# A change to a kernel

A Trainium2 kernel in Tile for eight cores. Each change is traced through the code before it is run; then its result is given, and at the end why.

## The inputs

From the reference program:

~~~python
D_MODEL = 2048
BATCH = 1
SEQ = 256
DEPTH = 2
GRID_W = 64
POOL_WINDOWS = (2, 4, 8, 16)
POOL_GROUPS = 4
POOL_GROUP_W = D_MODEL // 16
POOL_W = POOL_GROUPS * POOL_GROUP_W
ATT_HEAD_DIM = 128
ATT_HEADS = (D_MODEL - POOL_W) // ATT_HEAD_DIM
ATT_KV_HEADS = 4
ATT_GROUP = ATT_HEADS // ATT_KV_HEADS
Q_W = ATT_HEADS * ATT_HEAD_DIM
KV_W = ATT_KV_HEADS * ATT_HEAD_DIM
Q_BLOCK = 128
ROPE_THETA = 10000.0
AB_IN_W = POOL_W + Q_W + 2 * KV_W
AB_OUT_W = POOL_W + Q_W
MLSTM_HEADS = 8
MLSTM_HEAD_DIM = D_MODEL // MLSTM_HEADS
MLSTM_W = MLSTM_HEADS * MLSTM_HEAD_DIM
MLSTM_CHUNK = 64
C_IN_W = 4 * MLSTM_W + 4 * MLSTM_HEADS
FORGET_BIAS = 3.0
D_FF = 5632
CONV_WIDTH = 3
NORM_EPS = 1e-6
kernel_name = "hybrid_pool_gqa_mlstm_convffn_encoder"
_drawn_inputs = setup_float32
def setup_float32(seed: int = 0) -> dict:
    key = jax.random.key(0)
    ks = jax.random.split(key, 20)
    n_even = (DEPTH + 1) // 2
    n_odd = DEPTH // 2
    f32 = jnp.float32
    def dense(k, shape, fan_in):
        return jax.random.normal(k, shape, f32) * (fan_in ** -0.5)
    def gain(k, shape):
        return 1.0 + 0.02 * jax.random.normal(k, shape, f32)
    x = jax.random.normal(ks[0], (BATCH, SEQ, D_MODEL), f32)
    norm_mix = gain(ks[1], (DEPTH, D_MODEL))
    norm_ffn = gain(ks[2], (DEPTH, D_MODEL))
    w_in_ab = dense(ks[3], (n_even, D_MODEL, AB_IN_W), D_MODEL)
    pool_w = dense(ks[4], (n_even, POOL_GROUPS, POOL_GROUP_W, POOL_GROUP_W), POOL_GROUP_W)
    pool_scale = gain(ks[5], (n_even, POOL_W))
    q_norm = gain(ks[6], (n_even, ATT_HEAD_DIM))
    k_norm = gain(ks[7], (n_even, ATT_HEAD_DIM))
    w_out_ab = dense(ks[8], (n_even, AB_OUT_W, D_MODEL), AB_OUT_W)
    w_in_c = dense(ks[9], (n_odd, D_MODEL, C_IN_W), D_MODEL)
    gate_base = jnp.array([0.0, FORGET_BIAS, 0.0, FORGET_BIAS], f32)[None, :, None]
    b_gate_c = (gate_base + 0.1 * jax.random.normal(ks[10], (n_odd, 4, MLSTM_HEADS), f32)).reshape(
        n_odd, 4 * MLSTM_HEADS
    )
    h_norm_c = gain(ks[11], (n_odd, MLSTM_W))
    w_out_c = dense(ks[12], (n_odd, MLSTM_W, D_MODEL), MLSTM_W)
    w_up = dense(ks[13], (DEPTH, D_MODEL, 2 * D_FF), D_MODEL)
    conv_w = dense(ks[14], (DEPTH, CONV_WIDTH, 2 * D_FF), CONV_WIDTH)
    conv_b = 0.02 * jax.random.normal(ks[15], (DEPTH, 2 * D_FF), f32)
    w_down = dense(ks[16], (DEPTH, D_FF, D_MODEL), D_FF)
    return {
        "x": x,
        "norm_mix": norm_mix,
        "norm_ffn": norm_ffn,
        "w_in_ab": w_in_ab,
        "pool_w": pool_w,
        "pool_scale": pool_scale,
        "q_norm": q_norm,
        "k_norm": k_norm,
        "w_out_ab": w_out_ab,
        "w_in_c": w_in_c,
        "b_gate_c": b_gate_c,
        "h_norm_c": h_norm_c,
        "w_out_c": w_out_c,
        "w_up": w_up,
        "conv_w": conv_w,
        "conv_b": conv_b,
        "w_down": w_down,
    }
def setup_float32(seed=0):
    import zlib
    import numpy as np
    out = dict(_drawn_inputs(seed))
    spreads = {}
    factors = {'pool_scale': 4.151,
     'q_norm': 8.0,
     'k_norm': 8.0,
     'h_norm_c': 23.05,
     'norm_ffn': 3.138,
     'conv_b': 3.208}
    for name, (base, spread) in spreads.items():
        noise = np.random.default_rng([zlib.crc32(name.encode()), seed]).standard_normal(out[name].shape)
        drawn = base * np.exp(spread * noise) if base else spread * noise
        out[name] = jnp.asarray(drawn.astype(out[name].dtype))
    for name, factor in factors.items():
        out[name] = (out[name] * factor).astype(out[name].dtype)
    return out
def setup_inputs():
    return {k: jnp.asarray(v).astype(jnp.bfloat16) for k, v in setup_float32(0).items()}
~~~

## The kernel

This version passes the check below.

~~~python
import numpy as np
import ml_dtypes
import concourse.bass as bass
import concourse.tile as tile
from concourse import mybir
BF = mybir.dt.bfloat16
F32 = mybir.dt.float32
AF = mybir.ActivationFunctionType
OP = mybir.AluOpType
AX = mybir.AxisListType
ALL = ("core_a", "core_b", "hbm")
GROUPS = [list(range(8))]
S = 256
D = 2048
FS = 704
EPS = 1e-6
BIG = 1e30
DOWN = (((0, 0, 127), (1, 0, 129)), ((0, 0, 127), (1, 0, 65), (1, 65, 64)))
NT = (127, 129)
PIECES = ((0, 1, 2), (10,), (3, 4))
CHUNKS = ((0,), (1, 2))
def input_shard_spec():
    return {
        "w_out_ab": (None, None, ALL),
        "w_out_c": (None, None, ALL),
        "w_down": (None, None, ALL),
    }
def _tables():
    half, quarter = 64, 32
    inv = (1.0 / (np.float32(10000.0) ** (np.arange(0, half, 2, dtype=np.float32) / np.float32(half)))).astype(np.float32)
    t = np.arange(S)
    row = (t // 64).astype(np.float32)
    col = (t % 64).astype(np.float32)
    ar, ac = row[:, None] * inv[None], col[:, None] * inv[None]
    ang = np.concatenate([ar, ar, ac, ac], -1).astype(np.float32)
    cos, sin = np.cos(ang), np.sin(ang)
    sgn = np.ones((1, 128), np.float32)
    sgn[:, 0:32] = -1
    sgn[:, 64:96] = -1
    sins = sin * sgn
    rope = np.stack([cos.reshape(2, 128, 128), sins.reshape(2, 128, 128)], 0)
    rope = rope.transpose(2, 0, 1, 3).reshape(128, 512)
    i = np.arange(128)
    low = (i[:, None] <= i[None]).astype(np.float32)
    common = np.concatenate(
        [
            low,
            low.T,
            (1 - low) * BIG,
            (1 - low.T) * BIG,
        ],
        1,
    ).astype(np.float32)
    percore = np.zeros((8, 128, 10), np.float32)
    eye = np.zeros((8, 128, 128), ml_dtypes.bfloat16)
    ag = np.zeros((8, 2, 128, 256), ml_dtypes.bfloat16)
    for r in range(8):
        percore[r, :, r] = 1
        b = r % 2
        percore[r, :, 8] = b
        percore[r, :, 9] = 1 - b
        eye[r] = np.eye(128) * (1 - b)
        if b:
            w = (2, 4, 8, 16)[r // 2]
            m = np.zeros((S, S), np.float64)
            for tt in range(S):
                lo, hi = max(tt - w // 2, 0), min(tt + w // 2, S)
                m[lo:hi, tt] += 1.0 / (hi - lo)
                m[tt, tt] -= 1.0
            ag[r] = m.reshape(2, 128, 256)
    return rope.astype(np.float32), common, percore, eye, ag
def kernel(tc, ins, outs):
    nc = tc.nc
    V, A, G, T = nc.vector, nc.scalar, nc.gpsimd, nc.tensor
    out = outs[0]
    rope_np, common_np, percore_np, eyep_np, ag_np = _tables()
    d_rope = nc.inline_tensor(rope_np, name="c_rope")
    d_common = nc.inline_tensor(common_np, name="c_common")
    d_percore = nc.inline_tensor(percore_np.reshape(8 * 128, 10), name="c_percore")
    d_eyep = nc.inline_tensor(eyep_np.reshape(8 * 128, 128), name="c_eyep")
    d_ag = nc.inline_tensor(ag_np.reshape(8 * 256, 256), name="c_ag")
    d_idb = nc.inline_tensor(np.eye(128, dtype=ml_dtypes.bfloat16), name="c_idb")
    d_idf = nc.inline_tensor(np.eye(128, dtype=np.float32), name="c_idf")
    spid = nc.sync.partition_id()
    from contextlib import ExitStack
    es = ExitStack()
    es.enter_context(tc.manual_schedule(engines={mybir.EngineType.PE, mybir.EngineType.Pool, mybir.EngineType.DVE, mybir.EngineType.Activation}))
    sb = es.enter_context(tc.sbuf_pool(name="sb", bufs=1))
    pp = es.enter_context(tc.psum_pool(name="pp", bufs=8))
    def st(shape, dt=F32, name=None, **k):
        return sb.tile(shape, dt, name=name, **k)
    b_gath = [st([128, 8, 2, 128], BF, f"gath{c}") for c in range(2)]
    b_xa = [[st([128, 8, 1, 128], BF, f"xa{c}{m}") for m in range(2)] for c in range(2)]
    b_xm = st([128, 8, 2, 256], BF, "xm")
    b_sa = [[st([128, 8], F32, f"sa{l}{c}") for c in range(2)] for l in range(2)]
    b_sam = st([128, 8, 2], F32, "sam")
    b_al = [
        [st([128, 4, NT[c]] if p_[0] == 10 else [128, 8, len(p_), NT[c]], BF, f"al{i}{c}") for i, p_ in enumerate(PIECES)]
        for c in range(2)
    ]
    cc = es.enter_context(
        tc.collective(
            replica_groups=GROUPS,
            shared_outs=[t[:] for t in (*b_gath, *b_xa[0], *b_xa[1], b_xm, *b_sa[0], *b_sa[1], b_sam, *b_al[0], *b_al[1])],
            sems=34,
        )
    )
    sems = iter(cc.sems)
    def send(dst, src, pat="R p a f -> S p R a f", **sizes):
        sem = next(sems)
        kw = dict(sizes=sizes) if sizes else {}
        inc = cc.remote_dma_broadcast_einops(dst, src, remote_sem=sem, repeat=pat, **kw)
        cc.wait_inc(sem, inc, acquire=[dst])
    es0 = ExitStack()
    s0 = es0.enter_context(tc.sbuf_pool(name="s0", bufs=1))
    def s0t(shape, dt=F32, name=None, tag=None):
        return s0.tile(shape, dt, name=name, **(dict(tag=tag) if tag else {}))
    def ps(shape, dt=F32, name="ps"):
        return pp.tile(shape, dt, name=name, tag="ps")
    stream, small, window = [], [], [3]
    gated = []
    def pump(n, after):
        for k in range(min(n, len(gated))):
            wload(*gated.pop(0), after=after if k == 0 else None)
    def wload(dst, src, after=None):
        ins_ = nc.sync.dma_start(out=dst, in_=src)
        inst = getattr(ins_, "ins", ins_)
        stream.append(inst)
        if len(stream) > 16 + window[0]:
            tc.add_manual_dep(
                inst,
                stream[-1 - window[0]].name,
                mybir.DependencyInfo(mybir.DependencyClass.Sync, mybir.DependencyReason.DATA),
                reason="stream window",
            )
        if after is not None:
            tc.add_manual_dep(
                inst,
                getattr(after, "ins", after).name,
                mybir.DependencyInfo(mybir.DependencyClass.Sync, mybir.DependencyReason.DATA),
                reason="exchange first",
            )
        for _ in range(min(2 if len(small) > 8 else 1, len(small))):
            o_, i_ = small.pop(0)
            sm = nc.sync.dma_start(out=o_, in_=i_)
            if len(stream) > 32:
                tc.add_manual_dep(
                    getattr(sm, "ins", sm),
                    stream[-1 - window[0]].name,
                    mybir.DependencyInfo(mybir.DependencyClass.Sync, mybir.DependencyReason.DATA),
                    reason="stream window",
                )
    onesb = st([128, 128], BF, "onesb")
    V.memset(onesb[:], 1.0)
    onesf = st([128, 128], F32, "onesf")
    V.memset(onesf[:], 1.0)
    mhalf = st([128, 8], F32, "mhalf")
    V.memset(mhalf[:], -0.5)
    def rsqrt(o, i, n):
        G.tensor_tensor(o, i, mhalf[:, 0:n], OP.pow)
    def warm(n):
        p = ps([128, 128], name="warm")
        for i in range(n):
            T.matmul(p[:], lhsT=onesb[:], rhs=onesb[:], start=i == 0, stop=i == n - 1)
    idb = st([128, 128], BF, "idb")
    idf = st([128, 128], F32, "idf")
    x_sb = [s0t([128, 2, 1024], BF, f"x_sb{h}", tag=f"x_sb{h}") for h in range(2)]
    stg0 = s0t([16, 128], BF, "stg0")
    A.dma_start(out=stg0[:], in_=ins["norm_mix"][0, :].rearrange("(k p) -> k p", p=128))
    A.dma_start(out=idb[:], in_=d_idb[:, :])
    def load_x(i):
        nc.sync.dma_start(
            out=x_sb[i // 2][:, :, 512 * (i % 2) : 512 * (i % 2) + 512],
            in_=ins["x"][0, :, 512 * i : 512 * i + 512].rearrange("(t p) d -> p t d", p=128),
        )
    load_x(0)
    j_s = spid // 2
    b_s = spid % 2
    wab = ins["w_in_ab"]
    c0 = 512 + j_s * 384 + b_s * 256
    c1 = (1 - b_s) * (512 + j_s * 384 + 128) + b_s * (j_s * 128)
    ck = 2048 + j_s * 128
    cv_ = 2560 + j_s * 128
    cols = [nc.sync.snap(c) for c in (ck, cv_, c0, c1)]
    def sload(dst, src):
        small.append((dst, src))
    rowv = st([1, 544], BF, "rowv")
    sload(rowv[:, 0:128], ins["q_norm"][0:1, :])
    sload(rowv[:, 128:256], ins["k_norm"][0:1, :])
    rope = s0t([128, 2, 2, 128], F32, "rope")
    sload(rope[:].rearrange("p a b c -> p (a b c)"), d_rope[:, :])
    sload(idf[:], d_idf[:, :])
    pc = st([128, 10], F32, "pc")
    sload(pc[:], d_percore[bass.ds(spid * 128, 128), :])
    agm = s0t([128, 2, 256], BF, "agm")
    sload(agm[:], d_ag[bass.ds(spid * 256, 256), :].rearrange("(a p) t -> p a t", p=128))
    eyep = s0t([128, 128], BF, "eyep")
    sload(eyep[:], d_eyep[bass.ds(spid * 128, 128), :])
    pw = s0t([128, 128], BF, "pw")
    sload(pw[:], ins["pool_w"][0, bass.ds(j_s, 1), :, :].rearrange("a c d -> (a c) d"))
    x_own = st([128, 2, 256], BF, "x_own")
    sload(x_own[:], ins["x"][0, :, bass.ds(spid * 256, 256)].rearrange("(a p) d -> p a d", p=128))
    stg1 = st([7, 128], BF, "stg1")
    stgc = [st([11, 4, 128], BF, f"stgc{l}") for l in range(2)]
    gpid = nc.gpsimd.partition_id()
    for l in (-1, 0, 1):
        src = ins["norm_mix"][1, bass.ds(gpid * 256, 256)] if l < 0 else ins["norm_ffn"][l, bass.ds(gpid * 256, 256)]
        G.dma_start(out=stg1[2 + 2 * l : 4 + 2 * l, :], in_=src.rearrange("(m p) -> m p", p=128))
    gj = nc.gpsimd.snap(gpid // 2 * 128)
    G.dma_start(out=stg1[6:7, :], in_=ins["pool_scale"][0:1, bass.ds(gj, 128)])
    w_ab = st([128, 16, 512], BF, "w_ab", tag="w16")
    hold, small[:] = list(small), []
    for n in range(16):
        kg, i = (n // 2) % 4, n % 2 + 2 * (n // 8)
        wload(
            w_ab[:, 4 * kg : 4 * kg + 4, 128 * i : 128 * i + 128],
            wab[0, 512 * kg : 512 * kg + 512, bass.ds(cols[i], 128)].rearrange("(k p) c -> p k c", p=128),
        )
        if n in (1, 3, 5):
            load_x(1 + n // 2)
        if n == 3:
            small.extend(hold[:2])
        if n == 8:
            small.extend(hold[2:4])
    gofs = nc.sync.snap(spid * FS)
    vofs = nc.sync.snap(spid * FS + 5632)
    def load_conv(l):
        gofs, vofs = nc.gpsimd.snap(gpid * FS), nc.gpsimd.snap(gpid * FS + 5632)
        def sload(o_, i_):
            G.dma_start(out=o_, in_=i_)
        for gv, o in enumerate((gofs, vofs)):
            t5, h = slice(5 * gv, 5 * gv + 5), slice(64 * gv, 64 * gv + 64)
            cw, cb = ins["conv_w"], ins["conv_b"]
            sload(stgc[l][t5, 0:3, :], cw[l, :, bass.ds(o, 640)].rearrange("j (t c) -> t j c", c=128))
            sload(stgc[l][10:11, 0:3, h], cw[l, :, bass.ds(o + 640, 64)].rearrange("j (t c) -> t j c", t=1))
            sload(stgc[l][t5, 3, :], cb[l, bass.ds(o, 640)].rearrange("(t c) -> t c", c=128))
            sload(stgc[l][10:11, 3, h], cb[l, bass.ds(o + 640, 64)].rearrange("(t c) -> t c", t=1))
    small.extend(hold[4:])
    sload(rowv[:, 256:288], ins["b_gate_c"][0:1, :])
    load_conv(0)
    load_conv(1)
    wo0 = st([128, 16, 256], BF, "wo0", tag="wo")
    for j in range(4):
        wload(
            wo0[:, 4 * j : 4 * j + 3, :],
            ins["w_out_ab"][0, 128 * (4 + 3 * j) : 128 * (7 + 3 * j), :].rearrange("(k p) c -> p k c", p=128),
        )
    wload(
        wo0[:].rearrange("p (j t) c -> p j t c", t=4)[:, :, 3, :],
        ins["w_out_ab"][0, 0:512, :].rearrange("(k p) c -> p k c", p=128),
    )
    def load_up(l, ch, free=99):
        a, n = ((0, 384), (384, 320))[ch]
        w = st([128, 16, 2, n], BF, f"wup{ch}", tag=f"wup{ch}")
        for kg in range(4):
            for o in (gofs, vofs):
                o_ = nc.sync.snap(o + a)
                ld = (
                    w[:, 4 * kg : 4 * kg + 4, int(o is vofs), :],
                    ins["w_up"][l, 512 * kg : 512 * kg + 512, bass.ds(o_, n)].rearrange("(k p) c -> p k c", p=128),
                )
                if free > 0:
                    wload(*ld)
                else:
                    gated.append(ld)
                free -= 1
        return w
    def load_down(l):
        w = st([128, 8, 5, 256], BF, "wdn", tag="wdn")
        wr = st([128, 4, 256], BF, "wdr", tag="wdr")
        rows = ins["w_down"][l, :, :].rearrange("(r q) c -> r q c", q=FS)
        for r in range(8):
            sload(wr[16 * r : 16 * r + 16, :, :], rows[r, 640:704, :].rearrange("(p a) c -> p a c", a=4))
        for r in range(8):
            wload(w[:, r, :, :], rows[r, 0:640, :].rearrange("(t p) c -> p t c", p=128))
        return w, wr
    window[0] = 4
    wup0 = [load_up(0, 0, 6), load_up(0, 1, 0)]
    A.preload_act_table_set("exp_and_others")
    warm(24)
    p = ps([128, 16], BF, name="g0")
    T.transpose(p[:], stg0[:], idb[0:16, 0:16])
    g0 = st([128, 16], F32, "g0")
    V.tensor_copy(g0[:], p[:])
    xh = s0t([128, 16, 256], BF, "xh")
    xl = s0t([128, 16, 256], BF, "xl")
    def x_T(dg):
        p = ps([128, 2, 256], BF, name="xT")
        for i in range(2):
            o = 128 * ((2 * dg + i) % 8)
            for tt in range(2):
                T.transpose(p[:, i, 128 * tt : 128 * tt + 128], x_sb[dg // 4][:, tt, o : o + 128], idb[:])
        for i in range(2):
            dt = 2 * dg + i
            A.activation(xh[:, dt, :], p[:, i, :], AF.Identity, scale=g0[:, dt : dt + 1])
        for i in range(2):
            dt = 2 * dg + i
            V.scalar_tensor_tensor(xl[:, dt, :], p[:, i, :], g0[:, dt : dt + 1], xh[:, dt, :], OP.mult, OP.subtract)
    ssx = s0t([128, 2, 2], F32, "ssx")
    junk = s0t([128, 1024], BF, "junk", tag="junk")
    msx = s0t([128, 2], F32, "msx")
    rx = s0t([128, 2], F32, "rx")
    msxe = s0t([128, 2], F32, "msxe")
    pkv = [ps([128, 256], name=f"kv{tt}") for tt in range(2)]
    pq = [ps([128, 256], name=f"q{tt}") for tt in range(2)]
    def inproj(k, tt, q):
        sl = slice(128 * tt, 128 * tt + 128)
        p, o, n = (pq[tt], 256, 256) if q else (pkv[tt], 0, 128)
        hi = dict(lhsT=xh[:, k, sl], rhs=w_ab[:, k, o : o + 256], skip_group_check=True)
        lo = dict(lhsT=xl[:, k, sl], rhs=w_ab[:, k, o : o + n], skip_group_check=True)
        if k < 15:
            T.matmul(p[:], start=k == 0, stop=False, **hi)
        T.matmul(p[:, 0:n], start=False, stop=False, **lo)
        if k == 15:
            T.matmul(p[:], start=False, stop=True, **hi)
    rowb = st([128, 256], F32, "rowb")
    prow = ps([128, 256], name="rowb")
    x_T(0)
    x_T(1)
    warm(8)
    for dg in range(8):
        if dg in (1, 3, 4, 5):
            x_T(dg + 2)
        if dg == 6:
            T.matmul(prow[:], lhsT=onesb[0:1, :], rhs=rowv[:, 0:256], start=True, stop=True)
            V.tensor_copy(rowb[:], prow[:])
        for k in (2 * dg, 2 * dg + 1):
            for tt in range(2):
                inproj(k, tt, 0)
        if dg in (0, 2):
            x_T(dg + 2)
    def x_squares(h):
        for tt in range(2):
            A.activation(junk[:], x_sb[h][:, tt, :], AF.Square, accum_out=ssx[:, h, tt : tt + 1])
    x_squares(0)
    cosg = s0t([128, 2, 3, 128], F32, "cosg")
    sing = s0t([128, 2, 3, 128], F32, "sing")
    sc = 128.0**-0.5
    def rope_tables(u):
        for tt in range(2):
            gr = rowb[:, 0:128] if u < 2 else rowb[:, 128:256]
            f = 1.0 if u < 2 else sc
            V.scalar_tensor_tensor(cosg[:, tt, u, :], rope[:, 0, tt, :], f, gr, OP.mult, OP.mult)
            for a in range(2):
                V.scalar_tensor_tensor(
                    sing[:, tt, u, :].rearrange("p (h a c) -> p h a c", h=2, a=2)[:, :, a, :],
                    rope[:, 1, tt, :].rearrange("p (h a c) -> p h a c", h=2, a=2)[:, :, a, :],
                    f,
                    gr.rearrange("p (h a c) -> p h a c", h=2, a=2)[:, :, 1 - a, :],
                    OP.mult,
                    OP.mult,
                )
    def x_stat():
        V.tensor_tensor(msx[:], ssx[:, 0, :], ssx[:, 1, :], OP.add)
        V.tensor_scalar(msx[:], msx[:], 1.0 / D, EPS, OP.mult, OP.add)
        rsqrt(rx[:], msx[:], 2)
        V.tensor_scalar(msxe[:], msx[:], EPS, None, OP.mult)
    qT = s0t([128, 2, 256], F32, "qT")
    kT = s0t([128, 256], F32, "kT")
    uv = s0t([128, 2, 2, 128], BF, "uv")
    rq = s0t([128, 2, 3], F32, "rq")
    jk = s0t([128, 128], BF, "jk")
    def vw(z):
        return z.rearrange("p (u a c) -> p u a c", a=2, c=32)
    class Rope:
        def __init__(self, tt, us, src):
            self.tt, self.u0, self.n, self.src = tt, us[0], len(us), src
            n = self.n
            self.ssq = s0t([128, n], F32, f"ssq{tt}{n}")
            self.t1 = s0t([128, n, 128], F32, f"t1{tt}{n}")
            self.t2 = s0t([128, n, 128], F32, f"t2{tt}{n}")
        def squares(self):
            for u in range(self.n):
                A.activation(jk[:], self.src[:, 128 * u : 128 * u + 128], AF.Square, accum_out=self.ssq[:, u : u + 1])
        def mul1(self):
            V.tensor_tensor(
                self.t1[:].rearrange("p u c -> p (u c)"), self.src[:, 0 : 128 * self.n],
                cosg[:, self.tt, self.u0 : self.u0 + self.n].rearrange("p u c -> p (u c)"), OP.mult,
            )
        def mul2(self):
            for a in range(2):
                V.tensor_tensor(
                    vw(self.t2[:].rearrange("p u c -> p (u c)"))[:, :, a, :],
                    vw(self.src[:, 0 : 128 * self.n])[:, :, 1 - a, :],
                    vw(sing[:, self.tt, self.u0 : self.u0 + self.n].rearrange("p u c -> p (u c)"))[:, :, a, :],
                    OP.mult,
                )
            V.tensor_tensor(self.t1[:], self.t1[:], self.t2[:], OP.add)
        def rms(self):
            V.tensor_scalar(self.ssq[:], self.ssq[:], 1.0 / 128, msxe[:, self.tt : self.tt + 1], OP.mult, OP.add)
            rsqrt(rq[:, self.tt, self.u0 : self.u0 + self.n], self.ssq[:], self.n)
    def k_T():
        rk = [Rope(tt, (2,), pkv[tt]) for tt in range(2)]
        for r in rk:
            r.squares()
        x_squares(1)
        for r in rk:
            r.mul1()
            r.mul2()
        rope_tables(0)
        x_stat()
        for r in rk:
            r.rms()
        for tt in range(2):
            A.activation(uv[:, tt, 1, :], pkv[tt][:, 128:256], AF.Identity, scale=rx[:, tt : tt + 1])
        rope_tables(1)
        for tt in range(2):
            V.tensor_scalar(rk[tt].t1[:, 0, :], rk[tt].t1[:, 0, :], rq[:, tt, 2:3], None, OP.mult)
        return [r.t1 for r in rk]
    pkT = [None]
    def kT_pe(t1k):
        pkT[0] = ps([128, 2, 128], name="kT")
        for tt in range(2):
            T.transpose(pkT[0][:, tt, :], t1k[tt][:, 0, :], idf[:])
    def kT_out():
        V.tensor_copy(kT[:], pkT[0][:].rearrange("p t c -> p (t c)"))
    def q_T(tt, t1):
        pt_ = []
        for u in (1, 0):
            pt_.append(ps([128, 128], name="qT"))
            T.transpose(pt_[-1][:], t1[:, u, :], idf[:])
        V.tensor_copy(qT[:, 1, 128 * tt : 128 * tt + 128], pt_[0][:])
        A.activation(qT[:, 0, 128 * tt : 128 * tt + 128], pt_[1][:], AF.Copy)
    psc = [None, None]
    def scores(tq):
        psc[tq] = [None, None]
        for h in (1, 0):
            p = psc[tq][h] = ps([128, 256], name="scores")
            T.matmul(p[:], lhsT=qT[:, h, 128 * tq : 128 * tq + 128], rhs=kT[:], start=True, stop=True)
    rope_tables(2)
    t1k = k_T()
    for k in range(8):
        for tt in range(2):
            inproj(k, tt, 1)
    for k in range(8, 16):
        inproj(k, 0, 1)
    kT_pe(t1k)
    for k in range(8, 13):
        inproj(k, 1, 1)
    rq0, rq1 = (Rope(tt, (0, 1), pq[tt]) for tt in range(2))
    w2 = s0t([128, 128], BF, "w2")
    rq0.mul1()
    rq0.mul2()
    rq0.squares()
    kT_out()
    q_T(0, rq0.t1)
    rq0.rms()
    for k in range(13, 16):
        inproj(k, 1, 1)
    rq1.mul1()
    rq1.mul2()
    rq1.squares()
    A.activation(uv[:, 0, 0, :], pq[0][:, 128:256], AF.Identity, scale=rx[:, 0:1])
    scores(0)
    po = [ps([128, 128], name="poolatt") for _ in range(2)]
    def pool_mm(tq):
        for s_ in range(2):
            T.matmul(po[tq][:], lhsT=uv[:, s_, 0, :], rhs=agm[:, s_, 128 * tq : 128 * tq + 128], start=s_ == 0, stop=False)
    att_all = b_gath
    att = [st([128, 2, 128], BF, f"att{c}") for c in range(2)]
    mx = s0t([128, 2, 2], F32, "mx")
    nm = s0t([128, 2, 2], F32, "nm")
    sm = s0t([128, 2, 2], F32, "sm")
    rs = s0t([128, 2, 2], F32, "rs")
    P = [[s0t([128, 256], BF, f"P{tq}{h}") for h in range(2)] for tq in range(2)]
    PT = [[s0t([128, 2, 128], BF, f"PT{tq}{h}") for h in range(2)] for tq in range(2)]
    def row_max(tq, h):
        V.tensor_reduce(mx[:, tq, h : h + 1], psc[tq][h][:], AX.X, OP.max)
    def neg_max(tq, h):
        V.scalar_tensor_tensor(nm[:, tq, h : h + 1], mx[:, tq, h : h + 1], -1.0, rq[:, tq, h : h + 1], OP.mult, OP.mult)
    def exps(tq, h):
        A.activation(
            P[tq][h][:], psc[tq][h][:], AF.Exp, bias=nm[:, tq, h : h + 1], scale=rq[:, tq, h : h + 1],
            accum_out=sm[:, tq, h : h + 1],
        )
    def normalize(tq, h):
        V.reciprocal(rs[:, tq, h : h + 1], sm[:, tq, h : h + 1])
        if h:
            V.tensor_scalar(P[tq][h][:], P[tq][h][:], rs[:, tq, h : h + 1], pc[:, 9:10], OP.mult, OP.mult)
        else:
            V.tensor_scalar(P[tq][h][:], P[tq][h][:], rs[:, tq, h : h + 1], None, OP.mult)
    def transpose_P(tq, h):
        p = ps([128, 2, 128], BF, name=f"PT{h}")
        for s_ in range(2):
            T.transpose(p[:, s_, :], P[tq][h][:, 128 * s_ : 128 * s_ + 128], idb[:])
        V.tensor_copy(PT[tq][h][:], p[:])
    o1 = [s0t([128, 128], BF, f"o1{tq}") for tq in range(2)]
    def attend1(tq):
        for s_ in range(2):
            T.matmul(po[tq][:], lhsT=uv[:, s_, 1, :], rhs=PT[tq][1][:, s_, :], start=False, stop=s_ == 1)
        V.tensor_copy(o1[tq][:], po[tq][:])
    def attend0(tq):
        pa = ps([128, 128], name="att0")
        for s_ in range(2):
            T.matmul(pa[:], lhsT=uv[:, s_, 1, :], rhs=PT[tq][0][:, s_, :], start=s_ == 0, stop=s_ == 1)
        py = ps([128, 128], name="att1")
        T.matmul(py[:], lhsT=w2[:], rhs=o1[tq][:], start=True, stop=True)
        A.activation(att[tq][:, 0, :], pa[:], AF.Copy)
        i_ = V.tensor_scalar(att[tq][:, 1, :], py[:], sc2[:, 0:1], None, OP.mult)
        send(att_all[tq][:], att[tq][:])
        return i_
    pvec = ps([128, 7], BF, name="vec")
    T.transpose(pvec[:], stg1[:], idb[0:7, 0:7])
    vec = st([128, 7], F32, "vec")
    sc2 = s0t([128, 1], F32, "sc2")
    row_max(0, 1)
    neg_max(0, 1)
    exps(0, 1)
    q_T(1, rq1.t1)
    row_max(0, 0)
    neg_max(0, 0)
    exps(0, 0)
    rq1.rms()
    warm(4)
    scores(1)
    normalize(0, 1)
    V.tensor_copy(vec[:], pvec[:])
    V.scalar_tensor_tensor(w2[:], pw[:], pc[:, 8:9], eyep[:], OP.mult, OP.add)
    A.activation(uv[:, 1, 0, :], pq[1][:, 128:256], AF.Identity, scale=rx[:, 1:2])
    normalize(0, 0)
    V.scalar_tensor_tensor(sc2[:], vec[:, 6:7], pc[:, 8:9], pc[:, 9:10], OP.mult, OP.add)
    transpose_P(0, 1)
    pool_mm(0)
    pool_mm(1)
    row_max(1, 1)
    transpose_P(0, 0)
    neg_max(1, 1)
    attend1(0)
    row_max(1, 0)
    sent0 = attend0(0)
    neg_max(1, 0)
    pump(1, sent0)
    exps(1, 1)
    exps(1, 0)
    warm(12)
    normalize(1, 1)
    transpose_P(1, 1)
    warm(9)
    normalize(1, 0)
    transpose_P(1, 0)
    attend1(1)
    warm(5)
    pump(1, attend0(1))
    A.preload_act_table_set("silu_and_others")
    warm(3)
    xres = st([128, 2, 256], F32, "xres")
    xrg = st([128, 2, 256], F32, "xrg")
    class Chunk:
        def __init__(self, c, gcol_, n, l, seeded, gnext):
            self.c, self.g, self.n, self.l, self.seeded, self.gnext = c, gcol_, n, l, seeded, gnext
            self.sl = slice(128 * c, 128 * c + 128)
            self.xa, self.sa = b_xa[c], b_sa[l][c]
            self.msg = [st([128, 1, 128], BF, f"msg{n}{m}", tag=f"msg{c}{m}") for m in range(2)]
            self.sq = st([128, 2, 128], BF, f"sq{n}", tag=f"sqb{c}")
        def send_x(self, p):
            self.p = p
            for m in range(2):
                g = vec[:, self.g + m : self.g + m + 1]
                if self.seeded:
                    i_ = V.tensor_scalar(self.msg[m][:, 0, :], p[m][:], g, None, OP.mult)
                    A.activation(self.sq[:, m, :], p[m][:], AF.Square)
                else:
                    i_ = V.scalar_tensor_tensor(self.msg[m][:, 0, :], p[m][:], g, xrg[:, m, self.sl], OP.mult, OP.add)
                send(self.xa[m][:], self.msg[m][:])
            for m in range(2):
                if self.seeded:
                    A.activation(xres[:, m, self.sl], p[m][:], AF.Copy)
                else:
                    V.tensor_tensor(xres[:, m, self.sl], p[m][:], xres[:, m, self.sl], OP.add)
                    A.activation(self.sq[:, m, :], xres[:, m, self.sl], AF.Square)
            return i_
        def send_stat(self):
            pss = ps([128, 1], name="pss")
            for m in range(2):
                T.matmul(pss[:], lhsT=self.sq[:, m, :], rhs=onesb[:, 0:1], start=m == 0, stop=m == 1)
            ssm = st([128, 1], F32, f"ssm{self.n}", tag=f"ssm{self.c}")
            V.tensor_copy(ssm[:], pss[:])
            send(self.sa[:], ssm[:], "R p f -> S p (R f)")
            if self.gnext is not None:
                for m in range(2):
                    g = self.gnext + m
                    V.tensor_scalar(xrg[:, m, self.sl], xres[:, m, self.sl], vec[:, g : g + 1], None, OP.mult)
        def rstd(self):
            ss = st([128, 1], F32, f"ss{self.n}", tag=f"ss{self.c}")
            V.tensor_reduce(ss[:], self.sa[:], AX.X, OP.add)
            V.tensor_scalar(ss[:], ss[:], 1.0 / D, EPS, OP.mult, OP.add)
            self.rc = st([128, 1], F32, f"rc{self.n}", tag=f"rc{self.c}")
            rsqrt(self.rc[:], ss[:], 1)
        def bcast(self):
            pb = ps([128, 128], name="rb")
            T.matmul(pb[:], lhsT=self.rc[:].to_broadcast([128, 128]), rhs=idf[:], start=True, stop=True)
            self.rb = st([128, 128], F32, f"rb{self.n}", tag=f"rb{self.c}")
            return A.activation(self.rb[:], pb[:], AF.Copy)
    def out_proj(chunks, wo, src, seed, np_):
        def one(c, m):
            p = ps([128, 128], name="wout")
            if seed is not None:
                T.matmul(p[:], lhsT=seed[:, c, 128 * m : 128 * m + 128], rhs=idb[:], start=True, stop=False)
            for k in range(16):
                T.matmul(
                    p[:], lhsT=wo[:, k, 128 * m : 128 * m + 128], rhs=src[c][:, k // 2, k % 2, :],
                    start=seed is None and k == 0, stop=k == 15,
                )
            return p
        a = [one(0, 0), one(0, 1)]
        pump(np_, chunks[0].send_x(a))
        b = [one(1, 0)]
        chunks[0].send_stat()
        b.append(one(1, 1))
        pump(99, chunks[1].send_x(b))
        chunks[0].rstd()
    chunks = [Chunk(c, 2, f"f0{c}", 0, True, 0) for c in range(2)]
    out_proj(chunks, wo0, att_all, x_own, 0)
    assert not small
    wdn0 = load_down(0)
    es0.close()
    top = es.enter_context(tc.sbuf_pool(name="top", bufs=1, reuse_waits="tile"))
    qofs = nc.sync.snap(spid * 256)
    wgr = st([128, 16, 32], BF, "wgr")
    common = top.tile([128, 4, 128], F32, name="common")
    w_qk = st([128, 16, 2, 256], BF, "w_qk", tag="w16")
    w_vo = top.tile([128, 16, 2, 256], BF, name="w_vo")
    wo1 = st([128, 16, 256], BF, "wo1", tag="wo")
    sload(rowv[:, 288:544], ins["h_norm_c"][0:1, bass.ds(qofs, 256)])
    sload(common[:].rearrange("p a b -> p (a b)"), d_common[:, :])
    wload(wgr[:], ins["w_in_c"][0, :, 8192:8224].rearrange("(k p) c -> p k c", p=128))
    for i in range(4):
        for kg in range(4):
            wload(
                (w_qk, w_vo)[i // 2][:, 4 * kg : 4 * kg + 4, i % 2, :],
                ins["w_in_c"][0, 512 * kg : 512 * kg + 512, bass.ds(qofs + 2048 * i, 256)].rearrange("(k p) c -> p k c", p=128),
            )
    for kg in range(4):
        wload(
            wo1[:, 4 * kg : 4 * kg + 4, :],
            ins["w_out_c"][0, 512 * kg : 512 * kg + 512, :].rearrange("(k p) c -> p k c", p=128),
        )
    class FF:
        pass
    F_ = FF()
    def open_ff(l):
        F_.es = ExitStack()
        F_.p = F_.es.enter_context(tc.sbuf_pool(name=f"ff{l}", bufs=1, reuse_waits="tile"))
        F_.tmps = []
        for t in range(11):
            tm = F_.p.tile([128, 258], F32, name=f"tmp{l}_{t}")
            G.memset(tm[:, 0:1], 0.0)
            G.memset(tm[:, 257:258], 0.0)
            F_.tmps.append(tm)
    def fft(shape, dt, name, tag):
        return F_.p.tile(shape, dt, name=name, tag=tag)
    open_ff(0)
    def ffn(l, wup, wdn, chunks, out_fn):
        wd, wr = wdn
        cvec = st([128, 4, 11], F32, f"cvec{l}", tag="cvec")
        def conv_params():
            p = ps([128, 4, 12], BF, name="convw")
            for j in range(4):
                T.transpose(p[:, j, 0:11], stgc[l][:, j, :], idb[0:11, 0:11])
            V.tensor_copy(cvec[:], p[:, :, 0:11])
        def cv(j, t):
            return cvec[:, j, t : t + 1]
        def mm_up(c, t):
            xa = chunks[c].xa
            p = ps([128, 128], name=f"up{l}")
            order = [*range(0, 16, 2), *range(1, 16, 2)]
            for k in order:
                rhs = xa[k % 2][:, k // 2, 0, :]
                if t == 10:
                    for gv in range(2):
                        T.matmul(p[64 * gv : 64 * gv + 64, :], lhsT=wup[1][:, k, gv, 256:320], rhs=rhs, start=k == 0, stop=k == 15)
                else:
                    ch = int(t % 5 > 2)
                    o = 128 * (t % 5 - 3 * ch)
                    T.matmul(p[:], lhsT=wup[ch][:, k, t // 5, o : o + 128], rhs=rhs, start=k == 0, stop=k == 15)
            return p
        def st_mult(e):
            tmp, c = F_.tmps[e.t], e.c
            V.tensor_tensor(tmp[:, 1 + 128 * c : 129 + 128 * c], e.p[:], chunks[c].rb[:], OP.mult)
        def st_conv0(e):
            a, n, t = 1 + 127 * e.c, NT[e.c], e.t
            e.y = F_.p.tile([128, 129], F32, name=f"y{l}{e.c}{t}", tag="y", bufs=7)
            A.activation(e.y[:, 0:n], F_.tmps[t][:, a : a + n], AF.Identity, scale=cv(1, t), bias=cv(3, t))
        def st_conv(e):
            a, n, t, y = 1 + 127 * e.c, NT[e.c], e.t, e.y
            tmp = F_.tmps[t]
            V.scalar_tensor_tensor(y[:, 0:n], tmp[:, a - 1 : a - 1 + n], cv(0, t), y[:, 0:n], OP.mult, OP.add)
            V.scalar_tensor_tensor(y[:, 0:n], tmp[:, a + 1 : a + 1 + n], cv(2, t), y[:, 0:n], OP.mult, OP.add)
        def st_silu(e):
            np_, n = (64 if e.t == 10 else 128), NT[e.c]
            e.th = F_.p.tile([128, 129], F32, name=f"th{l}{e.c}{e.t}", tag="th", bufs=4)
            A.activation(e.th[0:np_, 0:n], e.y[0:np_, 0:n], AF.Silu)
            if e.t == 10:
                e.yv = F_.p.tile([64, 129], F32, name=f"yvr{l}{e.c}", tag="yvr", bufs=2)
                A.activation(e.yv[:, 0:n], e.y[64:128, 0:n], AF.Copy)
        def st_gate(e, yv):
            np_, n = (64 if e.t == 10 else 128), NT[e.c]
            V.tensor_tensor(e.dst, e.th[0:np_, 0:n], yv[0:np_, 0:n], OP.mult)
            if e.send is not None:
                i, own = e.send
                if PIECES[i][0] == 10:
                    send(b_al[e.c][i][:], own[:], "R (p a) f -> S (R p) a f", a=4)
                else:
                    send(b_al[e.c][i][:], own[:])
        class Step:
            pass
        steps = []
        for c, i in [(c, i) for ch in CHUNKS for c in range(2) for i in ch]:
                pc_ = PIECES[i]
                own = fft([64, NT[c]] if pc_[0] == 10 else [128, len(pc_), NT[c]], BF, f"a{i}{l}{c}", f"a{i}{c}")
                for jx, t in enumerate(pc_):
                    for t_ in (t,) if t == 10 else (t, t + 5):
                        e = Step()
                        e.c, e.t, e.send = c, t_, None
                        if t_ == 10 or t_ < 5:
                            e.dst = own[:] if t == 10 else own[:, jx, :]
                            if jx == len(pc_) - 1:
                                e.send = (i, own)
                        steps.append(e)
        lead = 2
        for k in range(lead):
            steps[k].p = mm_up(0, steps[k].t)
            if k == 0:
                conv_params()
                chunks[1].send_stat()
        chunks[0].bcast()
        for k in range(len(steps) + 3):
            if k + lead < len(steps):
                e = steps[k + lead]
                e.p = mm_up(e.c, e.t)
            if k == 1:
                chunks[1].rstd()
            if k == 3:
                chunks[1].bcast()
            if k < len(steps):
                st_mult(steps[k])
            if 0 <= k - 1 < len(steps):
                st_conv(steps[k - 1])
            if k < len(steps):
                st_conv0(steps[k])
            if 0 <= k - 1 < len(steps) and (steps[k - 1].t == 10 or steps[k - 1].t < 5):
                st_silu(steps[k - 1])
            if 0 <= k - 2 < len(steps):
                e = steps[k - 2]
                if e.t == 10:
                    st_gate(e, e.yv)
                elif e.t >= 5:
                    st_gate(steps[k - 3], e.y)
        res, late = [], []
        for c, a0, n in DOWN[l]:
            al = b_al[c]
            pm = [ps([128, n], name=f"down{l}") for _ in range(2)]
            parts = []
            for i, pc_ in enumerate(PIECES):
                if pc_[0] == 10:
                    parts.append([(wr, (a,), al[i][:, a, a0 : a0 + n]) for a in range(4)])
                else:
                    parts.append([(wd, (r, t), al[i][:, r, jx, a0 : a0 + n]) for r in range(8) for jx, t in enumerate(pc_)])
            if c == 0:
                ops = [(m, *o) for part in parts for m in range(2) for o in part]
            else:
                ops = [(m, *o) for m in range(2) for part in parts for o in part]
            left = [len(ops) // 2] * 2
            for i, (m, w_, ix, a_) in enumerate(ops):
                left[m] -= 1
                T.matmul(
                    pm[m][:], lhsT=w_[(slice(None), *ix, slice(128 * m, 128 * m + 128))], rhs=a_,
                    start=left[m] == len(ops) // 2 - 1, stop=left[m] == 0,
                )
                if i == 20 and late:
                    late.pop()()
            f = out_fn(c, a0, n, pm)
            if f is not None:
                late.append(f)
        while late:
            late.pop()()
    xm, sam = b_xm, b_sam
    sqm = st([128, 2, 256], BF, "sqm")
    ssmm = st([128, 2], F32, "ssmm")
    def mix_prep():
        gt = top.tile([128, 64, 8], F32, name="gt")
        V.tensor_tensor(
            gt[:], wgr[:].rearrange("p k (g h) -> p (k g) h", h=8), pc[:, 0:8].unsqueeze(1).to_broadcast([128, 64, 8]), OP.mult
        )
        with nc.allow_low_precision(reason="one non-zero term"):
            V.tensor_reduce(wg[:].rearrange("p k g -> p (k g)"), gt[:], AX.X, OP.add)
        p = ps([128, 32], name="bg")
        T.matmul(p[:], lhsT=onesb[0:1, :], rhs=rowv[:, 256:288], start=True, stop=True)
        V.tensor_tensor(bgt[:], p[:].rearrange("p (g h) -> p g h", h=8), pc[:, 0:8].unsqueeze(1).to_broadcast([128, 4, 8]), OP.mult)
        V.tensor_reduce(bgb[:], bgt[:], AX.X, OP.add)
        p = ps([128, 256], name="hnb")
        T.matmul(p[:], lhsT=onesb[0:1, :], rhs=rowv[:, 288:544], start=True, stop=True)
        V.tensor_scalar(hn[:], p[:], 0.5, None, OP.mult)
        G.tensor_copy(top_b[:], common[:, 0:2, :])
    wg = top.tile([128, 16, 4], BF, name="wg")
    bgt = top.tile([128, 4, 8], F32, name="bgt")
    bgb = top.tile([128, 4], F32, name="bgb")
    hn = top.tile([128, 256], F32, name="hn")
    top_b = top.tile([128, 2, 128], BF, name="top_b")
    zer = top.tile([128, 256], F32, name="zer")
    V.memset(zer[:], 0.0)
    def mix_send(c, a0, n, pm):
        if c:
            mix_prep()
        sl = slice(127 * c, 127 * c + n)
        msg = st([128, 2, n], BF, f"mmsg{c}")
        for m in range(2):
            V.scalar_tensor_tensor(msg[:, m, :], pm[m][:], vec[:, m : m + 1], xrg[:, m, sl], OP.mult, OP.add)
        send(xm[:, :, :, sl], msg[:])
        for m in range(2):
            V.tensor_tensor(xres[:, m, sl], pm[m][:], xres[:, m, sl], OP.add)
            A.activation(sqm[:, m, sl], xres[:, m, sl], AF.Square)
    def mix_stat():
        pss = ps([128, 2], name="pssm")
        for tt in range(2):
            for m in range(2):
                T.matmul(pss[:, tt : tt + 1], lhsT=sqm[:, m, 128 * tt : 128 * tt + 128], rhs=onesb[:, 0:1], start=m == 0, stop=m == 1)
        V.tensor_copy(ssmm[:], pss[:])
        send(sam[:], ssmm[:], "R p f -> S p R f")
        for m in range(2):
            V.tensor_scalar(xrg[:, m, :], xres[:, m, :], vec[:, 4 + m : 5 + m], None, OP.mult)
    pqk = [[ps([128, 256], name=f"qk{i}{m}") for m in range(2)] for i in range(2)]
    def qk_mm(c, i, ms=(0, 1)):
        sl = slice(127 * c, 127 * c + NT[c])
        for m in ms:
            for k in range(16):
                T.matmul(
                    pqk[i][m][:, sl], lhsT=w_qk[:, k, i, 128 * m : 128 * m + 128], rhs=xm[:, k // 2, k % 2, sl],
                    start=k == 0, stop=k == 15, skip_group_check=True,
                )
    ffn(0, wup0, wdn0, chunks, mix_send)
    qk_mm(0, 0)
    mix_stat()
    qk_mm(0, 1)
    window[0] = 4
    wup1 = [load_up(1, 0), load_up(1, 1, 0)]
    window[0] = 3
    F_.es.close()
    mxes = ExitStack()
    mx_pool = mxes.enter_context(tc.sbuf_pool(name="mx", bufs=1, reuse_waits="tile"))
    def mt(shape, dt=F32, name=None):
        return mx_pool.tile(shape, dt, name=name)
    A.preload_act_table_set("natural_log_exp_and_others")
    ss = mt([128, 2], F32, "ssm")
    V.tensor_reduce(ss[:], sam[:].rearrange("p r t -> p t r"), AX.X, OP.add)
    V.tensor_scalar(ss[:], ss[:], 1.0 / D, EPS, OP.mult, OP.add)
    rc = mt([128, 2], F32, "rcm")
    rsqrt(rc[:], ss[:], 2)
    irc = mt([128, 2], F32, "irc")
    V.tensor_tensor(irc[:], ss[:], rc[:], OP.mult)
    def xs(k, tt):
        return xm[:, k // 2, k % 2, 128 * tt : 128 * tt + 128]
    pg = ps([128, 2, 4], name="gates")
    for tt in range(2):
        for k in range(16):
            T.matmul(pg[:, tt, :], lhsT=xs(k, tt), rhs=wg[:, k, :], start=k == 0, stop=k == 15)
    qk_mm(1, 0)
    gates = mt([128, 2, 4], F32, "gates")
    for tt in range(2):
        V.scalar_tensor_tensor(gates[:, tt, :], pg[:, tt, :], rc[:, tt : tt + 1], bgb[:], OP.mult, OP.add)
    rch = mt([128, 2], F32, "rch")
    V.tensor_scalar(rch[:], rc[:], 0.5, None, OP.mult)
    gv = gates[:].rearrange("p t (d g) -> p t d g", g=2)
    lf = mt([128, 2, 2], F32, "lf")
    l1 = mt([128, 2, 2], F32, "l1")
    A.activation(lf[:], gv[:, :, :, 1], AF.Abs)
    A.activation(lf[:], lf[:], AF.Exp, scale=-1.0)
    A.activation(lf[:], lf[:], AF.Ln, bias=1.0)
    A.preload_act_table_set("exp_and_others")
    V.tensor_scalar(l1[:], gv[:, :, :, 1], 0.0, None, OP.min)
    V.tensor_tensor(lf[:], l1[:], lf[:], OP.subtract)
    lf3 = mt([128, 2, 2, 2], BF, "lf3")
    V.tensor_copy(lf3[:, :, :, 0], lf[:])
    V.tensor_tensor(lf3[:, :, :, 1], lf[:], lf3[:, :, :, 0], OP.subtract)
    qk_mm(1, 1, (0,))
    pf = ps([128, 2, 2, 2], name="F")
    lowb, lowTb = top_b[:, 0, :], top_b[:, 1, :]
    T.matmul(pf[:, 0, 0, :], lhsT=lowb, rhs=lf3[:, 0, 0, :], start=True, stop=True)
    T.matmul(pf[:, 0, 1, :], lhsT=lowb, rhs=lf3[:, 1, 0, :], start=True, stop=False)
    T.matmul(pf[:, 0, 1, :], lhsT=onesb[:], rhs=lf3[:, 0, 0, :], start=False, stop=True)
    T.matmul(pf[:, 1, 1, :], lhsT=lowTb, rhs=lf3[:, 1, 1, :], start=True, stop=True)
    T.matmul(pf[:, 1, 0, :], lhsT=lowTb, rhs=lf3[:, 0, 1, :], start=True, stop=False)
    T.matmul(pf[:, 1, 0, :], lhsT=onesb[:], rhs=lf3[:, 1, 1, :], start=False, stop=True)
    Fc = mt([128, 2, 2], F32, "Fc")
    V.tensor_reduce(Fc[:], pf[:], AX.X, OP.add)
    ac = mt([128, 2, 2], F32, "ac")
    V.tensor_tensor(ac[:], gv[:, :, :, 0].rearrange("p t d -> p d t"), Fc[:], OP.subtract)
    ac2 = mt([128, 2, 2, 2], BF, "ac2")
    V.tensor_copy(ac2[:, 0], ac[:])
    V.tensor_tensor(ac2[:, 1], ac[:], ac2[:, 0], OP.subtract)
    qk = mt([128, 2, 2, 256], BF, "qk")
    def qk_evict(i):
        for m in range(2):
            if i == 0:
                V.tensor_scalar(qk[:, i, m, :], pqk[i][m][:], 1.0 / 16, None, OP.mult)
            else:
                V.tensor_copy(qk[:, i, m, :], pqk[i][m][:])
    qk_evict(0)
    qk_mm(1, 1, (1,))
    pab = ps([128, 2, 256], name="aB")
    for d_ in range(2):
        for tt in range(2):
            for i in range(2):
                T.matmul(
                    pab[:, d_, 128 * tt : 128 * tt + 128], lhsT=ac2[:, i, d_, tt : tt + 1].to_broadcast([128, 128]), rhs=idb[:],
                    start=i == 0, stop=i == 1,
                )
    va = mt([128, 2, 256], BF, "va")
    og = mt([128, 2, 256], F32, "og")
    Mr = mt([128, 2, 256], F32, "Mr")
    qk_evict(1)
    V.tensor_tensor_scan(Mr[:, 0, :], pab[:, 0, :], zer[:], 0.0, OP.max, OP.max)
    V.tensor_tensor_scan(Mr[:, 1, ::-1], pab[:, 1, ::-1], zer[:], 0.0, OP.max, OP.max)
    Md = mt([128, 4, 128], F32, "Md")
    for d_ in range(2):
        G.tensor_tensor(
            Md[:, 2 * d_ : 2 * d_ + 2, :], Mr[:, d_, :].rearrange("p (t c) -> p t c", t=2),
            idf[:].unsqueeze(1).to_broadcast([128, 2, 128]), OP.mult,
        )
    def vo_mm(tt, i, at=None):
        p = ps([128, 256], name="vo")
        for k in range(16):
            if at is not None and k == 11:
                at()
            T.matmul(p[:], lhsT=xs(k, tt), rhs=w_vo[:, k, i, :], start=k == 0, stop=k == 15)
        return p
    pv = [vo_mm(0, 0)]
    Mk = mt([128, 2, 2, 128], F32, "Mk")
    for d_ in range(2):
        V.tensor_tensor(
            Mk[:, d_], Mr[:, d_, :].rearrange("p (t c) -> p t c", t=2), common[:, 2 + d_, :].unsqueeze(1).to_broadcast([128, 2, 128]), OP.add
        )
    E = mt([128, 2, 2, 256], F32, "E")
    A.activation(E[:, 0, 0, 128:256], Mr[:, 0, 128:256], AF.Exp, scale=-1.0, bias=ac[:, 0, 0:1])
    A.activation(E[:, 1, 1, 0:128], Mr[:, 1, 0:128], AF.Exp, scale=-1.0, bias=ac[:, 1, 1:2])
    for d_ in range(2):
        for s_ in range(2):
            A.activation(E[:, d_, s_, 128 * s_ : 128 * s_ + 128], Mk[:, d_, s_, :], AF.Exp, scale=-1.0, bias=ac[:, d_, s_ : s_ + 1])
    A.activation(va[:, 0, :], pv[0][:], AF.Identity, scale=rc[:, 0:1])
    pP = ps([128, 2, 256], name="P")
    for s_ in range(2):
        for m in range(2):
            T.matmul(pP[:, s_, :], lhsT=qk[:, 1, m, 128 * s_ : 128 * s_ + 128], rhs=qk[:, 0, m, :], start=m == 0, stop=m == 1)
    emm = mt([128, 2, 2], F32, "emm")
    V.tensor_reduce(emm[:].rearrange("p d t -> p (d t)"), Md[:], AX.X, OP.add)
    V.tensor_tensor(emm[:], Fc[:], emm[:], OP.add)
    A.activation(emm[:], emm[:], AF.Exp, scale=-1.0)
    sc_ = mt([128, 2, 2, 256], BF, "sc")
    rng = {(0, 0): slice(0, 256), (1, 0): slice(0, 128), (1, 1): slice(0, 256), (0, 1): slice(128, 256)}
    for (d_, s_), r_ in rng.items():
        V.scalar_tensor_tensor(sc_[:, d_, s_, r_], pP[:, s_, r_], rc[:, s_ : s_ + 1], E[:, d_, s_, r_], OP.mult, OP.mult)
    V.tensor_tensor(emm[:], emm[:], irc[:].unsqueeze(1).to_broadcast([128, 2, 2]), OP.mult)
    pv.append(vo_mm(1, 0))
    A.activation(va[:, 1, :], pv[1][:], AF.Identity, scale=rc[:, 1:2])
    srcs = {(0, 0): (0,), (0, 1): (0, 1), (1, 0): (0, 1), (1, 1): (1,)}
    pd = ps([128, 2, 2], name="den")
    pns = []
    for tt in range(2):
        for d_ in range(2):
            for i, s_ in enumerate(srcs[d_, tt]):
                T.matmul(
                    pd[:, tt, d_ : d_ + 1], lhsT=sc_[:, d_, s_, 128 * tt : 128 * tt + 128], rhs=onesb[:, 0:1],
                    start=i == 0, stop=i == len(srcs[d_, tt]) - 1,
                )
    for tt in range(2):
        p = ps([128, 2, 256], name="num")
        for d_ in range(2):
            for i, s_ in enumerate(srcs[d_, tt]):
                T.matmul(
                    p[:, d_, :], lhsT=sc_[:, d_, s_, 128 * tt : 128 * tt + 128], rhs=va[:, s_, :],
                    start=i == 0, stop=i == len(srcs[d_, tt]) - 1,
                )
        pns.append(p)
    dn = mt([128, 2, 2], F32, "dn")
    V.scalar_tensor_tensor(dn[:], pd[:], -1.0, emm[:].rearrange("p d t -> p t d"), OP.mult, OP.max)
    V.tensor_tensor(dn[:], pd[:], dn[:], OP.max)
    V.reciprocal(dn[:], dn[:])
    y_all = b_gath
    ssh = mt([128, 2], F32, "ssh")
    hs = mt([128, 2, 256], F32, "hs")
    rh = [mt([128, 1], F32, f"rh{tt}") for tt in range(2)]
    yn = [mt([128, 256], BF, f"yn{tt}") for tt in range(2)]
    def h_sum(tt):
        A.activation(hs[:, tt, :], pns[tt][:, 0, :], AF.Copy, scale=dn[:, tt, 0:1])
        V.scalar_tensor_tensor(hs[:, tt, :], pns[tt][:, 1, :], dn[:, tt, 1:2], hs[:, tt, :], OP.mult, OP.add)
    def h_norm(tt):
        jh = mt([128, 256], BF, f"jh{tt}")
        A.activation(jh[:], hs[:, tt, :], AF.Square, accum_out=ssh[:, tt : tt + 1])
        V.tensor_scalar(rh[tt][:], ssh[:, tt : tt + 1], 1.0 / 256, EPS, OP.mult, OP.add)
        rsqrt(rh[tt][:], rh[tt][:], 1)
    def h_scale(tt):
        V.scalar_tensor_tensor(hs[:, tt, :], hs[:, tt, :], rh[tt][:, 0:1], hn[:], OP.mult, OP.mult)
    def o_gate(tt, p_):
        A.activation(og[:, tt, :], p_[:], AF.Tanh, scale=rch[:, tt : tt + 1])
        V.scalar_tensor_tensor(yn[tt][:], og[:, tt, :], 1.0, hs[:, tt, :], OP.add, OP.mult)
    def y_out(tt):
        p = ps([128, 2, 128], BF, name="yT")
        for m in range(2):
            T.transpose(p[:, m, :], yn[tt][:, 128 * m : 128 * m + 128], idb[:])
        yT = mt([128, 2, 128], BF, f"yT{tt}")
        V.tensor_copy(yT[:], p[:])
        send(y_all[tt][:], yT[:])
    h_sum(0)
    h_norm(0)
    h_sum(1)
    po0 = vo_mm(0, 1)
    h_scale(0)
    o_gate(0, po0)
    h_norm(1)
    po1 = vo_mm(1, 1, lambda: y_out(0))
    h_scale(1)
    warm(8)
    o_gate(1, po1)
    A.preload_act_table_set("silu_and_others")
    y_out(1)
    warm(10)
    chunks = [Chunk(c, 4, f"f1{c}", 1, False, None) for c in range(2)]
    window[0] = 6
    out_proj(chunks, wo1, y_all, None, 0)
    wdn1 = load_down(1)
    def final(c, a0, n, pm):
        g0_ = 127 * c + a0
        fb = fft([128, 2, n], BF, f"fb{g0_}", f"fb{g0_}")
        for m in range(2):
            V.tensor_tensor(fb[:, m, :], pm[m][:], xres[:, m, g0_ : g0_ + n], OP.add)
        fin = fft([n, 256], BF, f"fin{g0_}", f"fin{g0_}")
        fin_all = (b_xm if c and a0 else b_gath[c])[0:n].rearrange("p r a f -> p (r a f)")[:, 0:2048]
        fin_all = fin_all.rearrange("p (r f) -> p r f", r=8)
        def rest():
            p = ps([128, 256], BF, name="fin")
            for m in range(2):
                T.transpose(p[0:n, 128 * m : 128 * m + 128], fb[:, m, :], idb[:])
            V.tensor_copy(fin[:], p[0:n, :])
            send(fin_all, fin[:], "R p f -> S p R f")
            nc.sync.dma_start(out=out[0, g0_ : g0_ + n, :].rearrange("p (r c) -> p r c", c=256), in_=fin_all)
        return rest
    mxes.close()
    open_ff(1)
    ffn(1, wup1, wdn1, chunks, final)
    F_.es.close()
    es.close()
~~~

## The check

Each version is built for the chip and then run in the instruction-level simulator with its race detector on. The run must end, and the outputs must be finite and agree with the reference within bounds. A version can fail by a data race, a semaphore race, a deadlock, NaN or inf, wrong values, a read of memory that it has not written, or a refusal by the build. The simulator fills memory that was never written with NaN and refuses most reads of bytes that still belong to an earlier tile. Tile gives a tile its slot at its first write; tiles of one tag take their slots in the order in which the code first writes them, while other ready work may be reordered; a deadlock over slots is found when the kernel is built.

## Change 1, to the kernel above

~~~diff
--- before.py
+++ after.py
@@ -529,7 +529,7 @@
     row_max(1, 0)
     sent0 = attend0(0)
     neg_max(1, 0)
-    pump(1, sent0)
+    pump(2, sent0)
     exps(1, 1)
     exps(1, 0)
     warm(12)
@@ -540,7 +540,6 @@
     transpose_P(1, 0)
     attend1(1)
     warm(5)
-    pump(1, attend0(1))
     A.preload_act_table_set("silu_and_others")
     warm(3)
     xres = st([128, 2, 256], F32, "xres")
~~~

### Trace

1. Hunk one alters `pump(1, sent0)` to `pump(2, sent0)`: one more pop from the `gated` list and one more `wload` on the sync queue, into tag `wup0` or `wup1`. Hunk two deletes `pump(1, attend0(1))`. The deleted line holds two calls: the pump, and its argument `attend0(1)`. The second touches two PSUM tiles of tag `ps`, `att[1]`, one semaphore from `cc.sems`, and `b_gath[1]`.

2. Contents of `gated`. `load_up(0, 0, 6)` makes 8 loads (4 values of `kg`, 2 of `o`); `free` runs 6 to 1 for six of them, so 2 are gated. `load_up(0, 1, 0)` gates all 8. That gives 10 entries. `pump(2, sent0)` runs k = 0 with `after=sent0` and k = 1 with `after=None`. `min(n, len(gated))` is 2, leaving 8. Before the change, 8 were also left after the two pumps.

3. Does the second load lose an order it needs? `after` carries the reason "exchange first", a placement of traffic. Both destinations are regions of weight tiles that nothing else writes, and the matmul that reads them depends on the DMA through the tile. The window dependency `stream[-1 - window[0]]` with `window[0] = 4` points at an earlier load, so no cycle arises. The remaining 8 leave in `out_proj`, by `pump(np_, ...)` with 0 and then `pump(99, chunks[1].send_x(b))`. All weight loads are still issued; hunk one closes on that `pump(99`.

4. What `attend0(1)` did: `pa` from `PT[1][0]`, `py` from `w2` and `o1[1]`, then `A.activation(att[tq][:, 0, :], ...)`, `V.tensor_scalar(att[tq][:, 1, :], ...)`, and `send(att_all[tq][:], att[tq][:])`. Is it called anywhere else? The only other call is `sent0 = attend0(0)`. `q_T`, `attend1(1)` and `transpose_P(1, 0)` remain, but none of them writes `att[1]` or sends. Therefore `att[1]` has no writer and no reader, and `o1[1]` and `PT[1][0]` are written without being read.

5. Semaphores. Sends in the earlier version: attention 2, f0 chunks 6, first FFN pieces 6, `mix_send` 2, `mix_stat` 1, `y_out` 2, f1 chunks 6, second FFN pieces 6, `final` 3. The sum is 34, matching `sems=34`. Now 33 are drawn. `next(sems)` shifts each later send by one index, identically on all eight cores, and `cc.wait_inc(sem, inc, ...)` sits in the same `send`, so no wait is left without its increment. Whether the builder objects to an unused semaphore is not printed.

6. PSUM. Tag `ps` has 8 slots; two fewer tiles are requested. The last access of `po[1]` is still `V.tensor_copy(o1[tq][:], po[tq][:])`, after which it can be released. No waiting allocation loses its release here.

7. Readers of `b_gath[1]`. `att_all = b_gath`, and `out_proj(chunks, wo0, att_all, x_own, 0)` follows. Trips: `one(0, 0)` and `one(0, 1)` read `src[0]`, filled by the send of `attend0(0)`. `one(1, 0)` starts with the seed matmul from `x_own`, then k = 0 reads `src[1][:, 0, 0, :]`, k = 8 reads `src[1][:, 4, 0, :]`, and k = 15 reads `src[1][:, 7, 1, :]`. All these are `b_gath[1]`.

8. Who writes `b_gath[1]` before that? Could the collective's `shared_outs` entry fill it? No line there stores data. The remaining writers are `send(y_all[tt][:], yT[:])` with tt = 1 in `y_out(1)`, and `final`, which writes through `fin_all`. Both come later in code order, and `y_out(1)` depends through `xm` on the result of this very projection. So no write of `b_gath[1]` can come before k = 0 of `one(1, 0)`, on any schedule.

9. What the read meets. `b_gath[1]` lies in `sb`, `bufs=1`, with its own name, so no earlier tile is shown supplying its bytes. The matmul takes 8 × 2 × 128 bf16 elements per partition that were never written. Were the read let through, NaN would enter `p`, then `msg`, `xa` and the residual.

10. Weighing. Hunk one is harmless. Hunk two removes the second half of the attention exchange along with the pump, and the first consequence is the unwritten operand at `one(1, 0)`, certain on every schedule. NaN in later tiles would be the consequence of that same read; a builder refusal of a tile read before its first write is a less likely form of it. The forecast is a read of memory never written, with NaN as the nearest alternative.

Verdict before the run: it reads memory that it has not written, or goes out of bounds (chance of passing: 2 in 100).

### Result

The version read memory that it had not written, or went out of bounds.

~~~text
concourse.bass_interp.WorkerFailure: Worker process crashed during simulation: 1 (exit code 1), 2 (exit code 1), 3 (exit code 1), 4 (exit code 1), 5 (exit code 1), 6 (exit code 1), 7 (exit code 1), 8 (exit code 1)
Worker 1 raised RuntimeError: Attempt to read data for sbuf tensor gath1_105 (id: 7) accessed memory that's uninitialized
(The other workers' errors are in this exception's `raised`, and on stderr.)
~~~

## Trying a fix

Steps 7 to 9 found this fault. The message's `gath1_105` is `b_gath[1]`, the tile named `gath1`, which `one(1, 0)` reads; its only earlier filler was the send in the deleted `attend0(1)`. The call must return without its pump, since `pump(2, sent0)` already issues both loads.

~~~diff
--- before.py
+++ after.py
@@ -541,4 +541,5 @@
     attend1(1)
     warm(5)
+    attend0(1)
     A.preload_act_table_set("silu_and_others")
     warm(3)
~~~

`attend0(1)` again fills `att[1]` and sends it into `b_gath[1]` before `one(1, 0)`, at its old place, so 34 semaphores and the old order of `ps` tiles return. Both gated loads now go out early, the second without an `after` edge; each writes its own region of a weight tile, keeps the stream window, and leaves 8 gated. No memory is added. The remaining risk is an order of waits on the sync queue, which looks small. Chance of passing: 95 in 100.

The patched version passed the check.

The run confirms that the missing call was the fault and that `pump(2, sent0)` passes beside it; the patched version was not run on a chip. The patch cures the fault, adds no order that the kernel before the change did not have, and keeps both hunks' effect on the pumps. "The call must return without its pump" is too strong: only keeping the change asks for that, and `pump(1, ...)` would find 8 entries left. By the code, the call could also stand before `warm(5)`; that was not run.

## Why change 1 failed

The rule comes from the check as stated: memory must be written before it is read. By the code, listing a tile in `shared_outs` stores no data in it. Before the change, the pump's argument supplied the data, and `acquire=[dst]` in its send made the later reads wait.

A chip would be harmed too (not run): by the code, the projection would multiply whatever SBUF held instead of attention results.

The trace in hindsight. The forecast was right, by the right cause. Steps 4, 7 and 8 decided it.

One slip, in step 9: "The matmul takes 8 × 2 × 128 bf16 elements per partition". Each matmul takes 128 of them; the sixteen of `one(1, 0)` that read the buffer together take 2048.

Step 5's doubt about an unused semaphore and step 10's about a builder refusal are settled for this build: the run reached simulation. The patched version, which keeps `pump(2, sent0)`, passed, which agrees with step 3 on the first hunk.

To carry over. When an edit removes a call whose argument is itself a call, list everything the inner call writes and sends, and check that each surviving reader of those buffers still has an earlier writer.
